# A change to a kernel

A Trainium2 kernel in raw Bass. Each change is traced through the code before it is run; then its result is given, and at the end why.

## The inputs

From the reference program:

~~~python
D_MODEL = 1024
BATCH = 1
SEQ = 2048
DEPTH = 1
CHUNK = 64
N_META = 16
HEAD_DIM = 64
N_Q_HEADS = 16
N_KV_HEADS = 2
Q_PER_KV = N_Q_HEADS // N_KV_HEADS
ATTN_WIDTH = N_Q_HEADS * HEAD_DIM
KV_WIDTH = N_KV_HEADS * HEAD_DIM
WINDOW = 128
WINDOW_CHUNKS = WINDOW // CHUNK
ROT_DIM = HEAD_DIM // 4
ROPE_THETA = 500000.0
POOL_WINDOWS = (2, 4, 8, 16)
N_POOL_GROUPS = len(POOL_WINDOWS)
POOL_WIDTH = D_MODEL
POOL_GROUP_DIM = POOL_WIDTH // N_POOL_GROUPS
MIX_WIDTH = ATTN_WIDTH + POOL_WIDTH
SPLIT_SIZES = (ATTN_WIDTH, KV_WIDTH, KV_WIDTH, ATTN_WIDTH, POOL_WIDTH, POOL_WIDTH)
IN_WIDTH = sum(SPLIT_SIZES)
SPLIT_POINTS = tuple(int(s) for s in np.cumsum(SPLIT_SIZES)[:-1])
EPS = 1e-6
NEG_INF = -1e30
kernel_name = "hymba_swa_sink_pool_hybrid"
_drawn_inputs = setup_inputs
def setup_inputs(seed: int = 0) -> dict:
    key = jax.random.key(seed)
    ks = jax.random.split(key, 9)
    f32 = jnp.float32
    x = jax.random.normal(ks[0], (BATCH, SEQ, D_MODEL), f32)
    meta_tokens = jax.random.normal(ks[1], (N_META, D_MODEL), f32)
    norm_gain = 1.0 + 0.02 * jax.random.normal(ks[2], (DEPTH, D_MODEL), f32)
    w_in = jax.random.normal(ks[3], (DEPTH, D_MODEL, IN_WIDTH), f32) * (D_MODEL ** -0.5)
    attn_sinks = jax.random.normal(ks[4], (DEPTH, N_Q_HEADS), f32)
    w_pool = jax.random.normal(ks[5], (DEPTH, N_POOL_GROUPS, POOL_GROUP_DIM, POOL_GROUP_DIM), f32) * (POOL_GROUP_DIM ** -0.5)
    pool_scale = 1.0 + 0.1 * jax.random.normal(ks[6], (DEPTH, POOL_WIDTH), f32)
    w_out = jax.random.normal(ks[7], (DEPTH, MIX_WIDTH, D_MODEL), f32) * (MIX_WIDTH ** -0.5)
    final_norm_gain = 1.0 + 0.02 * jax.random.normal(ks[8], (D_MODEL,), f32)
    return {"x": x, "meta_tokens": meta_tokens, "norm_gain": norm_gain, "w_in": w_in,
            "attn_sinks": attn_sinks, "w_pool": w_pool, "pool_scale": pool_scale,
            "w_out": w_out, "final_norm_gain": final_norm_gain}
def setup_inputs(seed=0):
    import zlib
    import numpy as np
    out = dict(_drawn_inputs(seed))
    spreads = {}
    factors = {'meta_tokens': 2.77, 'norm_gain': 5.472, 'attn_sinks': 8.0, 'final_norm_gain': 2.996}
    for name, (base, spread) in spreads.items():
        noise = np.random.default_rng([zlib.crc32(name.encode()), seed]).standard_normal(out[name].shape)
        drawn = base * np.exp(spread * noise) if base else spread * noise
        out[name] = jnp.asarray(drawn.astype(out[name].dtype))
    for name, factor in factors.items():
        out[name] = (out[name] * factor).astype(out[name].dtype)
    return out
~~~

## The kernel

This version passes the check below. Parts that the changes do not touch are left out, as marked.

~~~python
from contextlib import ExitStack
import numpy as np
import concourse.bass as bass
from concourse import mybir
F32 = mybir.dt.float32
F32R = mybir.dt.float32r
ACT = mybir.ActivationFunctionType
ALU = mybir.AluOpType
AXX = mybir.AxisListType.X
P = 128
D = 1024
KT = D // P
SEQ = 2048
META = 16
CH = 64
HD = 64
HALVES = 2
TOK = SEQ // HALVES
NTT = TOK // P
NCH = TOK // CH
TB = 512
NTB = TOK // TB
HT = 8
PT = 8
NG = 4
KEYS = META + 2 * CH
KPITCH = KEYS + META
# ... lines 28 to 33 left out
A_TILES = 2 + 2 * HT
GROUP_BLOCKS = 4
B_BLOCKS = NG * GROUP_BLOCKS
PRODUCTS = 7
C_STEPS = PRODUCTS * KT
C_BLOCKS = C_STEPS // 2
C_MID = PRODUCTS * (KT - 1)
TG = 2
# ... lines 42 to 52 stand in the diff
        arena = ctx.enter_context(nc.sbuf_tensor("arena", [P, (229344 - base - 64) // 4], F32))
        cursor = [base]
        def at(offset, name, shape, dt=F32):
            return nc.alloc_sbuf_tensor_at(name, shape, dt, offset=offset)
        def place(name, shape, dt=F32):
            size = 4 * int(np.prod(shape[1:]))
# ... lines 59 to 61 left out
        zh, zh_at = place("zh", [P, NTT, KT, P], F32R)
        zl, zl_at = place("zl", [P, NTT, KT, P], F32R)
# ... lines 64 to 66 left out
        gates, g_at = place("gates", [P, HT, TOK])
# ... lines 68 to 70 left out
        curaw = at(cu_at + 32 * D, "curaw", [P, 4, D])
        cout = at(cu_at + 48 * D, "cout", [P, 2, 2, D])
        meta_rows = at(g_at, "meta_rows", [META, D])
        qk, qk_at = place("qk", [P, NCH, 1 + HT, CH])
# ... lines 75 to 80 stand in the diff
        cursor[0] = pool_at + 16 * TOK
        cos_t = at(pool_at, "cos_t", [P, TOK])
# ... lines 83 to 88 stand in the diff
        pt, pt_at = place("pt", [P, 2, TB])
        ptm, _ = place("ptm", [P, TB], F32R)
        gsl_first, _ = place("gsl_first", [P, TB], F32R)
# ... lines 92 to 94 left out
        vm, _ = place("vm", [P, META])
        vmm, _ = place("vmm", [P, 2 * META])
        mprod, _ = place("mprod", [P, 2 * P])
# ... lines 98 to 103 stand in the diff
        gsh = at(u_at, "gsh", [P, 4, TB], F32R)
        wsum, wsum_at = place("wsum", [P, META + TOK])
        cph = at(u_at, "cph", [P, 2, 2 * 2 * P], F32R)
        cpl = at(wsum_at, "cpl", [P, 2, 2 * 2 * P], F32R)
# ... lines 108 to 123 left out
        wh, wl = wsplit[:, :, 0, :], wsplit[:, :, 1, :]
# ... lines 125 to 131 left out
        ps = ctx.enter_context(nc.psum_tensor("ps", [P, 8, TB], F32))
        OB, SPARE, PB = 4, 5, (6, 7)
        PTB, PTM = (SPARE, OB), PB[0]
        def sem(name):
            return ctx.enter_context(nc.semaphore(name))
# ... lines 137 to 145 left out
        w_in = [sem(f"w_in{i}") for i in range(2)]
        out_last = sem("out_last")
        out_done = [sem(f"out_done{i}") for i in range(TG)]
        zm_step = sem("zm_step")
        z_ssq, z_std, z_rstd, z_norm, z_t, z_hi, z_lo = (sem("z_" + n) for n in ("ssq", "std", "rstd", "norm", "t", "hi", "lo"))
        w_hi, w_lo, c_used = sem("w_hi"), sem("w_lo"), sem("c_used")
        pb_done = [sem(f"pb_done{i}") for i in range(2)]
        pb_free = [sem(f"pb_free{i}") for i in range(2)]
        rot_in, rot_sw, rot_sin, rot_cos, rot_done = (sem("rot_" + n) for n in ("in", "sw", "sin", "cos", "done"))
        v_in, v_t, v_tok = sem("v_in"), sem("v_t"), sem("v_tok")
# ... lines 156 to 158 left out
        tanh_r = sem("tanh_r")
# ... lines 160 to 170 left out
        f_ssq, f_std, f_rstd, f_out = sem("f_ssq"), sem("f_std"), sem("f_rstd"), sem("f_out")
# ... lines 172 to 175 left out
        cu_in = [sem(f"cu_in{i}") for i in range(4)]
        cp_in = [sem(f"cp_in{i}") for i in range(2)]
        cu_hi, cu_lo, cp_hi, cp_lo = sem("cu_hi"), sem("cu_lo"), sem("cp_hi"), sem("cp_lo")
# ... lines 179 to 190 stand in the diff
        BANK = [0, 4, 0, 4, 0, 4, 0]
        ANEW = [True, True, False, True, False, False, False]
        def c_bank(p, t):
            return ps[:, BANK[p] + t, :]
        def step_done(eng, h, s):
            p, k = divmod(s, KT)
            if k < KT - 1:
                eng.wait_ge(c_used, C_MID * h + (KT - 1) * p + k + 1)
            else:
                eng.wait_ge(c_done, C_ADDS * h + TPG * (p + 1))
# ... lines 201 to 207 stand in the diff
            return ps[:, 2 * kv + u // 2, u % 2 * KEYS:u % 2 * KEYS + KEYS]
        def settle(eng):
            eng.wait_ge(const_in, 32)
        def z_bank(h, t):
            if h == 0 and t < 4:
                return 4 + 2 * (t % 2)
            return (4, 6, 2, 4)[t] if t < 4 else 2 * (t % 3)
# ... lines 215 to 230 stand in the diff
        @block.sync
        def _(sp):
            def load(b, slot, src, size=1024, slot_first=False):
                if not slot_first:
                    sp.wait_ge(w_lo, b - 1)
                sp.dma_start(wraw[:, slot, 0:size], src).then_inc(w_in[slot], 16)
            def load_pool(g):
                if g >= 2:
                    sp.wait_ge(cp_lo, g - 1)
# ... lines 240 to 247 left out
            for t in range(2):
                sp.dma_start(xr[:, t, :], x[0, t]).then_inc(x_first[t], 16)
            sp.dma_start(gainn[:, :], gain_n).then_inc(gn_first, 16)
            load_pool(2)
            load_pool(3)
            for t in range(2, 4):
                sp.dma_start(xr[:, t, :], x[0, t]).then_inc(x_first[t], 16)
            load(0, 0, wa[0], slot_first=True)
            load(1, 1, wa[1], slot_first=True)
            for h in range(HALVES):
# ... lines 258 to 269 stand in the diff
                        load(block_b(h, g, 2 + r), r, wb[g, r])
                for p, (_, w_src) in enumerate(FACTORS):
                    if h == 0 and p == 2:
                        sp.wait_ge(wt_out, 16 * KT)
                    for i in range(KT // 2):
                        load(block_c(h, KT // 2 * p + i), i % 2, w_src[i])
            for t in range(TPG):
                sp.wait_ge(f_out, NTT * (HALVES - 1) + TPG + t + 1)
                there = out[HALVES - 1, t].rearrange("p (b n) -> p b n", n=TB)
# ... lines 279 to 286 left out
        def _(pool):
            gp = nc.gpsimd
# ... lines 289 to 309 left out
            for h in range(HALVES):
# ... lines 311 to 329 left out
                if h == 0:
# ... lines 331 to 341 left out
                    for kv in range(2):
                        last = gp.tensor_tensor(vmm[:, META * kv:META * kv + META], vm[:, :], cst[:, kv:kv + 1].to_broadcast([P, META]), ALU.mult)
# ... lines 344 to 351 left out
                for j in range(HT):
                    cols = slice(j % 2 * TB, j % 2 * TB + TB)
                    if j == 1:
                        pool.wait_ge(rot_done, (1 + HT) * h + 1)
                        window_keys(0, 0)
                    if h == 0:
                        if j == 0:
                            pool.wait_ge(z_t, NTT)
                            pool.wait_ge(z_norm, NTT)
# ... lines 361 to 366 stand in the diff
                        pool.wait_ge(t_in, 16 * (j + 1))
                        for i, (o, a, b) in enumerate(((b11, b12, b11), (b12, b22, b12), (b22, b22, b11), (b21, b21, b22))):
# ... lines 369 to 374 stand in the diff
                with pool.Fori(1, NCH // 2) as pair:
                    for slot in range(2):
                        window_keys(pair, slot)
                pool.wait_ge(s_done, NCH * (h + 1) + CREDIT)
# ... lines 379 to 385 stand in the diff
                    gp.dma_start(gainn[:, :], gain_n).then_inc(gn_in, 16)
                    pool.wait_ge(p_gate, PT * (h + 1))
                    load_tables(h + 1)
                for tg in (1, 0):
                    for t in range(TPG):
                        gp.dma_start(rows_in[tg][:, t, :, :], x[h, TPG * (1 - tg) + t].rearrange("p (b n) -> p b n", n=TB)).then_inc(res_in[tg], 16)
                if h + 1 < HALVES:
                    pool.wait_ge(c_used, C_MID * h + 1)
                    for t in range(TPG):
                        gp.dma_start(xr[:, t, :], x[h + 1, t]).then_inc(x_in[t], 16)
                pool.wait_ge(gs_lo, (C_STEPS - 1) * h + 4 * KT - 1)
                gp.dma_start(gainf1, gain_f.rearrange("p (b n) -> p b n", n=TB)).then_inc(gf_in, 16)
                for t in range(TPG):
                    store_row(h, 0, t)
            for tg in range(TG):
                pool.wait_ge(out_done[tg], 16 * TPG * (HALVES - tg))
# ... lines 402 to 414 stand in the diff
                return sc.activation(junk, src, ACT.Square, scale=1.0 / 32.0, accum_out=acc)
            def z_head(h, t):
                if h == 0 and t < 4:
# ... lines 418 to 421 left out
                act.wait_ge(z_ssq, NTT * h + t + 1)
                sc.activation(std[:, t % 4:t % 4 + 1], ssq[:, t % 4:t % 4 + 1], ACT.Sqrt, bias=epst).then_inc(z_std, 1)
# ... lines 424 to 427 left out
            def final_stats(h, t, spill=junk[:, :].rearrange("p (b n) -> p b n", n=TB)):
# ... lines 429 to 431 left out
                src, bias = rows[tg][i], epst
                if tg > 0:
                    act.wait_ge(f_bias, h + 1)
                    src, spill, bias = src[:, 1, :], spill[:, 1, :], f_b1[:, i:i + 1]
# ... lines 436 to 456 left out
            for h in range(HALVES):
# ... lines 458 to 527 left out
                sc.activation(vtok[:, :, :].rearrange("p m f -> p (m f)"), ps[:, 0:2, :].rearrange("p b n -> p (b n)"), ACT.Copy).then_inc(v_tok, 1)
                if h == 0:
                    act.wait_ge(vm_t, 1)
                    sc.activation(vmeta[0:32, :], ps[0:32, SPARE, 0:P], ACT.Copy)
                    sc.activation(vmeta[32:64, :], ps[0:32, SPARE, 0:P], ACT.Copy).then_inc(vm_hi, 1)
# ... lines 533 to 544 stand in the diff
                        for u in range(4):
                            i = sc.activation(probs[:, u, kv * KEYS:kv * KEYS + KEYS], score_tile(u, kv), ACT.Exp,
                                              bias=negm[:, 4 * kv + u:4 * kv + u + 1], scale=SCALE,
                                              accum_out=den[:, 4 * kv + u:4 * kv + u + 1])
                            if kv == 0 and u == 1:
# ... lines 550 to 556 stand in the diff
                        n = NCH * h + 4 * g + sub
                        def copy_out(tb):
                            if sub < 2:
                                act.wait_ge(pb_done[tb], use_b(h, g, sub) + 1)
                                if tb == 0:
                                    act.wait_ge(u_halo, (1 + PT) * h + 1 + 2 * g + sub + h)
                                sc.activation(ubuf[:, PRE + tb * TB:PRE + tb * TB + TB], ps[:, PB[tb], :], ACT.Copy).then_inc(u_in, 1)
# ... lines 564 to 570 left out
                        slot = sub % 2
# ... lines 572 to 581 left out
                        for kv in range(2):
                            sc.activation(pt[:, kv, :], ps[:, PTB[kv], :], ACT.Copy).then_inc(pt_hi, 1)
                        for u in range(4):
                            i = sc.activation(ptm[0:32, u * P:u * P + P], ps[32 * u:32 * u + 32, PTM, 0:P], ACT.Copy)
                        i.then_inc(pt_hi, 1)
                        act.wait_ge(pt_hi, 4 * n + 3)
                        sc.activation(ptm[64:96, :], ptm[0:32, :].bitcast(F32), ACT.Copy).then_inc(pt_hi, 1)
# ... lines 589 to 595 stand in the diff
                def gated_hi(s):
                    p, k = divmod(s, KT)
                    if s >= 4:
# ... lines 599 to 601 left out
                    sc.activation(gsh[:, s % 4, :], FACTORS[p][0][:, k, :], ACT.Copy).then_inc(gs_hi, 1)
                act.wait_ge(o_gate, NCH * (h + 1) + CREDIT)
# ... lines 604 to 632 left out
        def _(dve):
            ve = nc.vector
            def split_lo(b, slot, size=1024):
                dve.wait_ge(w_hi, b + 1)
                ve.tensor_tensor(wl[:, slot, 0:size], wraw[:, slot, 0:size], wh[:, slot, 0:size].bitcast(F32), ALU.subtract).then_inc(w_lo, 1)
# ... lines 638 to 695 left out
            for h in range(HALVES):
# ... lines 697 to 700 left out
                def swap(r):
                    dve.wait_ge(rot_in, 2 * r + 2)
                    hold()
                    ve.stream_shuffle(swapped[:, :], rotsrc[:, :], SWAP).then_inc(rot_sw, 1)
                    dve.wait_ge(rot_sw, r + 1)
                    ve.tensor_tensor(swapped[:, :], swapped[:, :], sin_t[:, :], ALU.mult).then_inc(rot_sin, 1)
                def rotate(r, dst):
                    dve.wait_ge(rot_sin, r + 1)
                    dve.wait_ge(rot_cos, r + 1)
                    hold()
                    ve.tensor_tensor(dst, rotsrc[:, :].rearrange("p (c t) -> p c t", t=CH),
                                     swapped[:, :].rearrange("p (c t) -> p c t", t=CH), ALU.add).then_inc(rot_done, 1)
# ... lines 713 to 715 left out
                def silu(dst, use, count, tb):
                    dve.wait_ge(tanh_r, count)
                    ve.scalar_tensor_tensor(dst, wsum[:, tb * TB:tb * TB + TB], 1.0, ps[:, PB[tb], :], ALU.add, ALU.mult).then_inc(pb_free[tb], 1)
# ... lines 719 to 749 left out
                else:
                    for t in range(TPG, NTT):
                        final_rows(h - 1, t)
# ... lines 753 to 767 stand in the diff
                        for kv in range(2):
                            empty = ps[:, 2 * kv:2 * kv + 2, 0:2 * KEYS].rearrange("p b (w s) -> p b w s", w=2)[:, :, :, CH + META * kv:2 * CH + META * kv]
                            ve.tensor_scalar(empty, empty, cst[:, 6:7], None, ALU.add).then_inc(s_mask, 1)
# ... lines 771 to 774 left out
                    ve.scalar_tensor_tensor(negm, mx, -SCALE, nsinks, ALU.mult, ALU.min).then_inc(s_negm, 1)
# ... lines 776 to 778 left out
                def attend_group(g, last):
                    for sub in range(4):
# ... lines 781 to 819 left out
                        for u in range(4):
                            i = ve.tensor_tensor(ptm[32:64, u * P:u * P + P], ps[32 * u:32 * u + 32, PTM, 0:P],
                                                 ptm[0:32, u * P:u * P + P].bitcast(F32), ALU.subtract)
                        i.then_inc(pt_lo, 1)
                        if not (last and sub == 3):
# ... lines 825 to 830 stand in the diff
                            i = 2 * g + sub - 2
                            for tb in range(NTB):
                                dve.wait_ge(pb_free[tb], FREES * h + HT + i + 1 + CREDIT)
                            ve.scalar_tensor_tensor(gates[:, HT + i, :], pooled[:, sub - 2, :], stat[:, bass.ds(56 + i, 1)],
                                                    gates[:, HT + i, :], ALU.mult, ALU.mult).then_inc(p_gate, 1)
# ... lines 836 to 843 left out
                def add_rows(p, t):
                    dve.wait_ge(c_done, C_ADDS * h + TPG * p + t + 1)
                    for tg, dh in GOES[p]:
                        there = rows_in[tg][:, t, dh, :]
# ... lines 848 to 850 left out
                for s in range(C_STEPS):
                    b = s // 2 + 1
                    if s % 2 == 0 and (b < C_BLOCKS or h + 1 < HALVES):
                        split_lo(block_c(h, b), b % 2)
                    if s + 3 < C_STEPS:
                        gated_lo(s + 3)
# ... lines 857 to 863 stand in the diff
                        dve.wait_ge(sum1, KT * h + k + 1)
                        ve.tensor_tensor(gate_half[2][:, k, :], gate_half[0][:, k, :], gate_half[2][:, k, :], ALU.subtract).then_inc(sum3, 1)
                    if p == 1 and k == 0:
                        dve.wait_ge(gs_first, h + 1)
                    if p == 1:
                        dve.wait_ge(sum3, KT * h + k + 1)
                        ve.tensor_tensor(gate_half[0][:, k, :], asum[:, k, :], gate_half[0][:, k, :], ALU.subtract).then_inc(sum2, 1)
# ... lines 871 to 897 left out
        def _(pe):
            te = nc.tensor
            def rhs_z(z, tb, k):
                return z[:, tb * (TB // P):(tb + 1) * (TB // P), k, :]
            def project_k0():
                pe.wait_ge(w_hi, block_a(h, 0) + 1)
                for pair in range(2):
                    cols = slice(2 * P * pair, 2 * P * (pair + 1))
# ... lines 906 to 912 left out
                for k in range(KT):
                    last = te.matmul(ps[:, 0, :], wh[:, 0, k * P:k * P + P], rhs_z(zl, 0, k), start=False, stop=k == KT - 1)
                last.then_inc(pb_done[0], 1)
            def project(slot, tb, k0, k1, bank=None):
                bank = tb if bank is None else bank
                for k in range(k0, k1):
                    w_h, w_l = wh[:, slot, k * P:k * P + P], wl[:, slot, k * P:k * P + P]
                    te.matmul(ps[:, PB[bank], :], w_h, rhs_z(zh, tb, k), start=k == 0, stop=False)
                    te.matmul(ps[:, PB[bank], :], w_h, rhs_z(zl, tb, k), start=False, stop=False)
                    last = te.matmul(ps[:, PB[bank], :], w_l, rhs_z(zh, tb, k), start=False, stop=k == KT - 1)
# ... lines 923 to 977 left out
            for h in range(HALVES):
# ... lines 979 to 1007 left out
                if h == 0:
                    pe.wait_ge(zm_step, 4)
                    for k in range(KT):
                        last = te.transpose(ps[:, SPARE, k * META:k * META + META], meta_rows[:, k * P:k * P + P], ident[0:META, 0:META])
# ... lines 1012 to 1031 left out
                for m in range(NTT):
                    last = te.transpose(ps[:, m // 4, (m % 4) * P:(m % 4) * P + P], wsum[:, m * P:m * P + P], ident[:, :])
                last.then_inc(v_t, 1)
                if h == 0:
                    pe.wait_ge(vmm_r, 1)
                    te.transpose(ps[0:32, SPARE, 0:P], vmm[:, :], ident[:, :]).then_inc(vm_t, 1)
                project(0, 1, 0, KT)
# ... lines 1039 to 1047 stand in the diff
                def scores(n, c):
                    pe.wait_ge(ks_in, n + 1)
                    for u in range(4):
                        for kv in range(2):
                            rows_kv = slice(kv * HD, kv * HD + HD)
                            window = slice(META * (1 - kv), META * (1 - kv) + KEYS)
                            last = te.matmul(score_tile(u, kv), qk[rows_kv, c, 1 + 2 * u:3 + 2 * u, :].rearrange("p j t -> p (j t)"),
# ... lines 1055 to 1060 stand in the diff
                        n = NCH * h + 4 * g + sub
                        slot = sub % 2
                        pe.wait_ge(w_lo, block_b(h, g, sub) + 1)
                        ut = PT * h + 2 * g + sub
                        def bank_free(tb, ahead=0):
                            if sub in (1, 2) if not ahead else sub < 2:
                                pe.wait_ge(u_in, 2 * (ut - 1 + ahead) + tb + 1)
                            else:
                                pe.wait_ge(pb_free[tb], FREES * h + HT + 2 * g + sub // 3 + (ahead if sub > 1 else 0) + CREDIT)
                        bank_free(0)
                        project(slot, 0, 0, KT)
                        if h == 0 and sub < 2:
# ... lines 1073 to 1078 stand in the diff
                        def transposes(kv):
                            for u in range(4):
                                last = te.transpose(ps[:, PTB[kv], u * P:u * P + P], probs[:, u, kv * KPITCH:kv * KPITCH + 2 * CH], ident[:, :])
                            return last
                        pe.wait_ge(p_ready, 2 * n + 2)
                        pe.wait_ge(o_gate, n + CREDIT)
# ... lines 1085 to 1102 left out
                def step(s, ts=range(TPG)):
                    p, k = divmod(s, KT)
                    slot, half = s // 2 % 2, slice(s % 2 * TB, s % 2 * TB + TB)
# ... lines 1106 to 1110 left out
                    for t in ts:
# ... lines 1112 to 1120 left out
                        w_h, w_l = wh[:, slot, half], wl[:, slot, half]
                        te.matmul(c_bank(p, t), g_h, w_h, start=ANEW[p] and k == 0, stop=False, skip_group_check=True)
                        te.matmul(c_bank(p, t), g_h, w_l, start=False, stop=False, skip_group_check=True)
                        last = te.matmul(c_bank(p, t), g_l, w_h, start=False, stop=k == KT - 1, skip_group_check=True)
# ... lines 1125 to 1137 left out
    half = HD // 4 // 2
# ... lines 1139 to 1157 left out
    cols = [np.arange(k0, k0 + P), np.arange(v0, v0 + P)]
    for j in range(HT):
        cols += [q0 + pairs[j], g0 + pairs[j]]
    wa = tiles(cols)
    cols = []
    for g in range(NG):
        cols += [np.arange(p0 + (2 * g + i) * P, p0 + (2 * g + i + 1) * P) for i in range(2)]
    wb = tiles(cols).reshape(NG, 2, P, KT * P)
    wu = np.ascontiguousarray(w[:, u0:p0].T.reshape(NG, 2, P, D))
    wp = np.ascontiguousarray(np.asarray(w_pool)[0].reshape(NG, 2, P, 2 * P).transpose(0, 2, 1, 3).reshape(NG, P, 4 * P))
    rows = np.concatenate(pairs + [HT * P + np.arange(PT * P)])
# ... lines 1169 to 1201 left out
~~~

## The check

Each version is built for the chip and then run in the instruction-level simulator with its race detector on. The run must end, and the outputs must be finite and agree with the reference within bounds. A version can fail by a data race, a semaphore race, a deadlock, NaN or inf, wrong values, a read of memory that it has not written, or a refusal by the build. The simulator fills memory that was never written with NaN and refuses most reads of bytes that still belong to an earlier tile.

## Change 1, to the kernel above

~~~diff
--- before.py
+++ after.py
@@ -42,11 +42,20 @@
 TPG = NTT // TG
 C_ADDS = PRODUCTS * TPG
 BLOCKS = A_TILES + B_BLOCKS + C_BLOCKS
+PAIR0 = 3
+NPROD = PRODUCTS * (HT - PAIR0)
+NBLK = (NPROD + 1) // 2
+EXTRA = NBLK - 2 * (HT - PAIR0)
+SKIP = 2 * (HT - PAIR0)
+assert NBLK % 2 == 0
 USES = A_TILES + B_BLOCKS
 FREES = HT + 2 * NG
 def build(nc, x, meta, wa, wu, wb, wp, wq, gain_n, gain_f, consts, ident_d, rot, rot_meta, out):
     wc = nc.dram_tensor("wc", (NG, 2, P, KT * P), F32, kind="Internal").ap()
     wt = nc.dram_tensor("wt", (4, KT // 2, P, 2 * TB), F32, kind="Internal").ap()
+    wat = nc.dram_tensor("wat", (NBLK, P, 2, TB), F32, kind="Internal").ap()
+    gd = nc.dram_tensor("gd", (HT - 1, P, TOK), F32, kind="Internal").ap()
+    za = nc.dram_tensor("za", (2, P, 4, TB), F32, kind="Internal").ap()
     ctx = ExitStack()
     with ctx:
         base = 16512
@@ -75,6 +84,9 @@
         gates = at(g_at, "gates_all", [P, HT + PT, TOK])
         rows = [[rows_in[0][:, t, :, :] for t in range(TPG)], [gates[:, NTB * t:NTB * (t + 1), 0:TB] for t in range(TPG)]]
         gainf1 = gates[:, HT - NTB:HT, TB:2 * TB]
+        s2h, s2l, s3h, s3l = (at(g_at + 8 * D * i, name, [P, 4, 4, P], F32R) for i, name in enumerate(("s2h", "s2l", "s3h", "s3l")))
+        s2f, s3f = (at(g_at + 8 * D * i, name, [P, 4, 4, P]) for i, name in ((1, "s2f"), (3, "s3f")))
+        zhf, zlf = at(zh_at, "zhf", [P, NTT, KT, P]), at(zl_at, "zlf", [P, NTT, KT, P])
         wraw, _ = place("wraw", [P, 2, 1024])
         wsplit, _ = place("wsplit", [P, 2, 2, 1024], F32R)
         pooled, pool_at = place("pooled", [P, 2, TOK])
@@ -83,6 +95,8 @@
         sin_t = at(pool_at + 4096, "sin_t", [P, TOK])
         gainn = at(pool_at + 8192, "gainn", [P, D])
         swapped = at(pool_at + 12288, "swapped", [P, TOK])
+        gstage = at(pool_at + 8192, "gstage", [P, TOK])
+        ta_g = at(pool_at + 8192, "ta_g", [P, 2, TB])
         junk = at(pool_at + 12288, "junk", [P, D])
         probs = at(pool_at + 8192, "probs", [P, 4, 2 * KEYS])
         r_at = cursor[0]
@@ -98,6 +112,9 @@
         assert cursor[0] <= r_at + 4 * 4096
         tq = at(r_at, "tq", [P, 4, TB])
         xr = at(r_at, "xr", [P, 4, D])
+        s4h, s4l = (at(r_at + 8 * D * i, name, [P, 4, 4, P], F32R) for i, name in enumerate(("s4h", "s4l")))
+        ta_q = at(r_at + 3 * 4096, "ta_q", [P, 2, TB])
+        s1f, s4f = (at(r_at + 8 * D * i, name, [P, 4, 4, P]) for i, name in enumerate(("s1f", "s4f")))
         cursor[0] = r_at + 4 * 4096
         ubuf, u_at = place("ubuf", [P, PRE + TOK])
         rotsrc = at(u_at, "rotsrc", [P, TOK])
@@ -179,12 +196,33 @@
         cm_done, cm_sb = sem("cm_done"), sem("cm_sb")
         wc_out = [sem(f"wc_out{i}") for i in range(2)]
         p_gate = sem("p_gate")
+        ta_in, ta_step, ta_out, wat_out = sem("ta_in"), sem("ta_step"), sem("ta_out"), sem("wat_out")
+        za_out, za_back = sem("za_out"), sem("za_back")
+        g_out, g_back = sem("g_out"), sem("g_back")
+        q_sum, q_hi, q_lo = sem("q_sum"), sem("q_hi"), sem("q_lo")
+        x_done, x_copy, x_gate = sem("x_done"), sem("x_copy"), sem("x_gate")
         def block_a(h, a):
             return BLOCKS * h + a
         def block_b(h, g, r):
-            return BLOCKS * h + A_TILES + GROUP_BLOCKS * g + r
+            return (BLOCKS + EXTRA) * h + A_TILES + GROUP_BLOCKS * g + r
         def block_c(h, b):
-            return BLOCKS * h + A_TILES + B_BLOCKS + b
+            return (BLOCKS + EXTRA) * h + A_TILES + B_BLOCKS + b
+        def block_s(b):
+            return BLOCKS + 2 + 2 * PAIR0 + b
+        def quarter(z, tokens, rows):
+            return z[:, 4 * tokens:4 * tokens + 4, 4 * rows:4 * rows + 4, :]
+        S_FACTORS = [(quarter(zh, 0, 0), quarter(zl, 0, 0)), (s3h, s3l), (s2h, s2l), (quarter(zh, 0, 1), quarter(zl, 0, 1)),
+                     (quarter(zh, 1, 0), quarter(zl, 1, 0)), (quarter(zh, 1, 1), quarter(zl, 1, 1)), (s4h, s4l)]
+        S_BANK = [0, 2, 0, 1, 0, 2, 0]
+        S_ANEW = [True, True, False, True, False, False, False]
+        T1_AT, T2_AT, T3_AT, T4_AT, B11_AT, B21_AT, B22_AT = 4, 2, 1, 5, 0, 3, 6
+        def gate_tile_at(h, j):
+            return gates[:, j, :] if h == 0 or j == HT - 1 else gstage[:, :]
+        def s_bank(j, i):
+            return ps[:, 3 * (j % 2) + S_BANK[i], :]
+        def wat_at(j, i):
+            q = PRODUCTS * (j - PAIR0) + i
+            return wat[q // 2, :, q % 2, :]
         gate_half = [gates[:, 0:HT, 0:TB], gates[:, HT:HT + PT, 0:TB], gates[:, 0:HT, TB:2 * TB], gates[:, HT:HT + PT, TB:2 * TB]]
         FACTORS = [(gate_half[0], wq[0]), (gate_half[1], wq[2]), (gate_half[0], wt[3]), (gate_half[2], wt[1]),
                    (asum, wt[0]), (gate_half[3], wt[2]), (gate_half[1], wq[3])]
@@ -201,7 +239,7 @@
         def use_a(h, a):
             return USES * h + a
         def use_b(h, g, r):
-            return USES * h + A_TILES + GROUP_BLOCKS * g + r
+            return (USES - SKIP) * h + A_TILES + GROUP_BLOCKS * g + r
         LAST_BLOCK = BLOCKS * HALVES - 1
         CREDIT = 1
         def score_tile(u, kv):
@@ -215,16 +253,16 @@
         def composed(eng):
             for parity in range(2):
                 eng.wait_ge(wc_out[parity], 16 * 2 * NG // 2)
-        def slot_free(eng, h, pos):
+        def slot_free(eng, h, pos, after_a=False):
             if isinstance(pos, int) and pos == 2:
                 eng.wait_ge(pb_done[0], USES * h + 2)
             elif not isinstance(pos, int) or pos > 2:
-                eng.wait_ge(pb_done[1], USES * h + pos - 1)
+                eng.wait_ge(pb_done[1], USES * h + pos - 1 - (SKIP * h if after_a else 0))
             elif h > 0:
                 slot_free_c(eng, h - 1, C_BLOCKS + pos)
         def slot_free_c(eng, h, b):
             if b < 2:
-                eng.wait_ge(pb_done[1], USES * (h + 1) + b - 1)
+                eng.wait_ge(pb_done[1], USES * (h + 1) - SKIP * h + b - 1)
             else:
                 step_done(eng, h, 2 * (b - 2) + 1)
         block = ctx.enter_context(nc.Block())
@@ -258,12 +296,53 @@
                 if h > 0:
                     for a in range(2):
                         load(block_a(h, a), a, wa[a])
-                with sp.Fori(1, A_TILES // 2) as i:
-                    for slot in range(2):
-                        load(block_a(h, 2 * i + slot), slot, wa[2 * i + slot])
+                if h == 0:
+                    with sp.Fori(1, A_TILES // 2) as i:
+                        for slot in range(2):
+                            load(block_a(h, 2 * i + slot), slot, wa[2 * i + slot])
+                else:
+                    def gates_out(j):
+                        sp.wait_ge(pb_free[0], FREES * h + j + 1 + CREDIT)
+                        sp.wait_ge(pb_free[1], FREES * h + j + 1 + CREDIT)
+                        sp.dma_start(gd[j], gstage[:, :]).then_inc(g_out, 16)
+                    for i in range(1, 1 + PAIR0):
+                        for slot in range(2):
+                            load(block_a(h, 2 * i + slot), slot, wa[2 * i + slot])
+                        if i == 1:
+                            sp.wait_ge(z_hi, NTT * HALVES)
+                            sp.wait_ge(z_lo, NTT * HALVES)
+                            for part, z in enumerate((zhf, zlf)):
+                                sp.dma_start(za[part].rearrange("p t (k c) -> p t k c", c=P), quarter(z, 1, 0)).then_inc(za_out, 16)
+                        if i >= 3:
+                            gates_out(i - 3)
+                    sp.wait_ge(ta_out, 16 * 4 * (HT - PAIR0))
+                    sp.wait_ge(wat_out, 16 * 3 * (HT - PAIR0))
+                    for b in range(NBLK):
+                        halves = min(2, NPROD - 2 * b)
+                        load(block_s(b), b % 2, wat[b, :, 0:halves, :], size=halves * TB)
+                        for j in range(HT - 1):
+                            if b == (2 * (j - PAIR0) + 5 if j < PAIR0 else (PRODUCTS * (j - PAIR0 + 2)) // 2):
+                                gates_out(j)
                 if h == 0:
                     composed(sp)
-                with sp.Fori(0, NG) as g:
+                if h > 0:
+                    for r in range(2):
+                        load(block_b(h, 0, r), r, wc[0, r])
+                    def gates_back(c):
+                        cols = slice(4 * CH * c, 4 * CH * (c + 1))
+                        sp.dma_start(gates[:, 0:HT - 1, cols], gd[:, :, cols].rearrange("j p t -> p j t")).then_inc(g_back, 16)
+                    sp.wait_ge(g_out, 16 * (HT - 1))
+                    sp.wait_ge(x_done, NPROD - PRODUCTS + T2_AT + 1)
+                    gates_back(0)
+                    sp.wait_ge(x_done, NPROD - PRODUCTS + T1_AT + 1)
+                    for part, z in enumerate((zhf, zlf)):
+                        sp.dma_start(quarter(z, 1, 0), za[part].rearrange("p t (k c) -> p t k c", c=P)).then_inc(za_back, 16)
+                    gates_back(1)
+                    for r in range(2):
+                        load(block_b(h, 0, 2 + r), r, wb[0, r])
+                    gates_back(2)
+                    gates_back(3)
+                with sp.Fori(h, NG) as g:
                     for r in range(2):
                         load(block_b(h, g, r), r, wc[g, r])
                     for r in range(2):
@@ -361,6 +440,13 @@
                         else:
                             pool.wait_ge(wt_out, 16 * j)
                         gp.dma_start(tq[:, :, :], wq[:, j // 2, :, cols].rearrange("q p n -> p q n")).then_inc(t_in, 16)
+                    if h == 0 and j >= PAIR0:
+                        if j == PAIR0:
+                            pool.wait_ge(zm_step, 4)
+                        else:
+                            pool.wait_ge(ta_out, 16 * 4 * (j - PAIR0))
+                        gp.dma_start(ta_q[:, :, :], wa[2 + 2 * j].rearrange("p (q n) -> p q n", n=TB)).then_inc(ta_in, 16)
+                        gp.dma_start(ta_g[:, :, :], wa[3 + 2 * j].rearrange("p (q n) -> p q n", n=TB)).then_inc(ta_in, 16)
                     times_cos((1 + HT) * h + 1 + j)
                     if h == 0:
                         b11, b12, b21, b22 = (tq[:, q, :] for q in range(4))
@@ -369,6 +455,18 @@
                             gp.tensor_tensor(o, a, b, ALU.subtract).then_inc(t_step, 1)
                             pool.wait_ge(t_step, 4 * j + i + 1)
                         gp.dma_start(wt[:, j // 2, :, cols].rearrange("q p n -> p q n"), tq[:, :, :]).then_inc(wt_out, 16)
+                    if h == 0 and j >= PAIR0:
+                        b12, b22, b11, b21 = (part[:, q, :] for part in (ta_g, ta_q) for q in range(2))
+                        pool.wait_ge(ta_in, 32 * (j - PAIR0 + 1))
+                        for i, (o, a, b) in enumerate(((b11, b12, b11), (b12, b22, b12), (b22, b22, b11), (b21, b22, b21))):
+                            gp.tensor_tensor(o, a, b, ALU.subtract).then_inc(ta_step, 1)
+                            pool.wait_ge(ta_step, 4 * (j - PAIR0) + i + 1)
+                        for there, part in ((T1_AT, b11), (T3_AT, b12), (T2_AT, b22), (T4_AT, b21)):
+                            gp.dma_start(wat_at(j, there), part).then_inc(ta_out, 16)
+                if h == 0:
+                    for j in range(PAIR0, HT):
+                        for there, tile, rows_half in ((B11_AT, 2 + 2 * j, 0), (B21_AT, 2 + 2 * j, 1), (B22_AT, 3 + 2 * j, 1)):
+                            gp.dma_start(wat_at(j, there), wa[tile, :, rows_half * TB:rows_half * TB + TB]).then_inc(wat_out, 16)
                 pool.wait_ge(rot_done, (1 + HT) * (h + 1))
                 gp.memset(ubuf[:, 0:PRE - META], 0.0).then_inc(u_halo, 1)
                 window_keys(0, 1)
@@ -379,7 +477,7 @@
                 pool.wait_ge(gs_hi, C_STEPS * h + 1)
                 gp.tensor_tensor(gsl_first[:, :], gates[:, 0, 0:TB], gsh[:, 0, :].bitcast(F32), ALU.subtract).then_inc(gs_first, 1)
                 pool.wait_ge(vw_in, NCH * (h + 1))
-                pool.wait_ge(pb_done[1], USES * (h + 1))
+                pool.wait_ge(pb_done[1], USES * (h + 1) - SKIP * h)
                 pool.wait_ge(o_done, NCH * (h + 1) + CREDIT)
                 gp.dma_start(gainf[:, :], gain_f).then_inc(gf_in, 16)
                 if h + 1 < HALVES:
@@ -402,13 +500,13 @@
         @block.scalar
         def _(act):
             sc = nc.scalar
-            def split_hi(h, pos, slot, size=1024):
+            def split_hi(h, pos, slot, size=1024, after_a=False):
                 if isinstance(pos, tuple):
                     b = block_c(h, *pos)
                     slot_free_c(act, h, *pos)
                 else:
-                    b = BLOCKS * h + pos
-                    slot_free(act, h, pos)
+                    b = BLOCKS * h + pos + (EXTRA * h if after_a else 0)
+                    slot_free(act, h, pos, after_a)
                 act.wait_ge(w_in[slot], 8 * (b - slot + 2))
                 sc.activation(wh[:, slot, 0:size], wraw[:, slot, 0:size], ACT.Copy).then_inc(w_hi, 1)
             def square(src, junk, acc):
@@ -533,12 +631,65 @@
                 def tanh(use, tb):
                     act.wait_ge(pb_done[tb], use + 1)
                     sc.activation(wsum[:, tb * TB:tb * TB + TB], ps[:, PB[tb], :], ACT.Tanh, scale=0.5).then_inc(tanh_r, 1)
-                with act.Fori(0, HT) as j:
+                def pair_a(j, split_next):
                     split_hi(h, 3 + 2 * j, 1)
                     to_rotary(h, 2 + 2 * j, (1 + HT) * h + 1 + j)
-                    split_hi(h, 4 + 2 * j, 0)
+                    split_next(j)
                     for tb in range(NTB):
                         tanh(use_a(h, 3 + 2 * j), tb)
+                def split_s(b):
+                    if b < 2:
+                        act.wait_ge(pb_done[1], USES * h + 2 * PAIR0 + 1 + b)
+                    else:
+                        act.wait_ge(x_done, min(2 * b - 2, NPROD))
+                    size = min(2, NPROD - 2 * b) * TB if b < NBLK else 2 * TB
+                    act.wait_ge(w_in[b % 2], 8 * (block_s(b) - b % 2 + 2))
+                    sc.activation(wh[:, b % 2, 0:size], wraw[:, b % 2, 0:size], ACT.Copy).then_inc(w_hi, 1)
+                def sum_hi(dst, src, count):
+                    act.wait_ge(q_sum, count)
+                    sc.activation(dst, src[:, :, :, :], ACT.Copy).then_inc(q_hi, 1)
+                def to_pair(j, half):
+                    return qk[:, half * NCH // 2:(half + 1) * NCH // 2, 1 + j, :]
+                def chunks(bank):
+                    return bank.rearrange("p (c t) -> p c t", t=CH)
+                if h == 0:
+                    with act.Fori(0, HT) as j:
+                        pair_a(j, lambda j: split_hi(h, 4 + 2 * j, 0))
+                else:
+                    for j in range(PAIR0):
+                        pair_a(j, lambda j: split_hi(h, 4 + 2 * j, 0) if j + 1 < PAIR0 else split_s(0))
+                        if j == PAIR0 - 2:
+                            sum_hi(s3h[:, :, :, :], s3f, 5)
+                            sum_hi(s2h[:, :, :, :], s2f, 6)
+                    split_s(1)
+                    for q in range(NPROD):
+                        jj, i = divmod(q, PRODUCTS)
+                        j = PAIR0 + jj
+                        if i < 3:
+                            act.wait_ge(x_done, q + 1)
+                            if i == 1:
+                                act.wait_ge(g_out, 16 * j)
+                                sc.activation(gate_tile_at(h, j)[:, TB:2 * TB], s_bank(j, i), ACT.Copy).then_inc(x_copy, 1)
+                            else:
+                                sc.activation(to_pair(j, i // 2), chunks(s_bank(j, i)), ACT.Copy).then_inc(x_copy, 1)
+                        if i in (4, 6):
+                            tb = 1 if i == 4 else 0
+                            if i == 4:
+                                act.wait_ge(x_gate, jj + 1)
+                            else:
+                                act.wait_ge(x_done, q + 1)
+                            act.wait_ge(pb_free[tb], FREES * h + j + CREDIT)
+                            src = gate_tile_at(h, j)[:, TB:2 * TB] if i == 4 else s_bank(j, i)
+                            sc.activation(wsum[:, tb * TB:tb * TB + TB], src, ACT.Tanh, scale=0.5).then_inc(tanh_r, 1)
+                        if q % 2 == 1 and (q + 1) // 2 + 1 <= NBLK:
+                            split_s((q + 1) // 2 + 1)
+                        if q == 1:
+                            act.wait_ge(za_out, 32)
+                            act.wait_ge(pb_done[1], USES * h + 2 * PAIR0 + 2)
+                            sum_hi(quarter(zh, 1, 0), s1f, 8)
+                        if q == 2:
+                            act.wait_ge(q_lo, 3)
+                            sum_hi(s4h[:, :, :, :], s4f, 8)
                 def exponents(n):
                     act.wait_ge(s_negm, n + 1)
                     for kv in range(2):
@@ -550,7 +701,14 @@
                                 act.wait_ge(s_sarg, n + 1)
                                 sc.activation(esink, sarg, ACT.Exp)
                         i.then_inc(s_exp, 1)
-                split_hi(h, A_TILES + 1, 1)
+                if h == 0:
+                    split_hi(h, A_TILES + 1, 1)
+                else:
+                    split_s(NBLK + 1)
+                if h == 0:
+                    act.wait_ge(ta_out, 16 * 4 * (HT - PAIR0))
+                else:
+                    act.wait_ge(g_out, 16 * (HT - 1))
                 exponents(NCH * h)
                 def attend_group(g, last):
                     for sub in range(4):
@@ -589,7 +747,7 @@
                         copy_out(1)
                         if not (last and sub == 3):
                             exponents(n + 1)
-                            split_hi(h, A_TILES + GROUP_BLOCKS * g + sub + 2, sub % 2)
+                            split_hi(h, A_TILES + GROUP_BLOCKS * g + sub + 2, sub % 2, after_a=True)
                 with act.Fori(0, NG - 1) as g:
                     attend_group(g, False)
                 attend_group(NG - 1, True)
@@ -753,15 +911,89 @@
                 if h == 0:
                     dve.wait_ge(vm_hi, 1)
                     ve.tensor_tensor(vmeta[64:96, :], ps[0:32, SPARE, 0:P], vmeta[0:32, :].bitcast(F32), ALU.subtract).then_inc(vm_done, 1)
-                with dve.Fori(0, HT) as j:
+                def pair_a(j, sums=((), (), ())):
                     split_lo(block_a(h, 3 + 2 * j), 1)
                     swap((1 + HT) * h + 1 + j)
+                    for part in sums[0]:
+                        part()
                     split_lo(block_a(h, 4 + 2 * j), 0)
                     rotate((1 + HT) * h + 1 + j, qk[:, :, 1 + j, :])
-                    if h > 0:
-                        dve.wait_ge(out_done[1], 16 * TPG * h)
+                    for part in sums[1]:
+                        part()
+                    if h > 0 and j > 0:
+                        dve.wait_ge(g_out, 16 * j)
                     for tb in range(NTB):
-                        silu(gates[:, j, tb * TB:tb * TB + TB], use_a(h, 3 + 2 * j), (2 * HT + 2 * PT) * h + 2 * j + tb + 1, tb)
+                        silu(gates[:, j, tb * TB:tb * TB + TB] if h == 0 else gstage[:, tb * TB:tb * TB + TB], use_a(h, 3 + 2 * j), (2 * HT + 2 * PT) * h + 2 * j + tb + 1, tb)
+                    for part in sums[2]:
+                        part()
+                def q_f(tokens, rows, dst):
+                    ve.tensor_tensor(dst[:, :, :, :], quarter(zhf, tokens, rows), quarter(zlf, tokens, rows), ALU.add).then_inc(q_sum, 1)
+                def q_op(count, dst, a, b, op):
+                    dve.wait_ge(q_sum, count)
+                    ve.tensor_tensor(dst[:, :, :, :], a[:, :, :, :], b[:, :, :, :], op).then_inc(q_sum, 1)
+                def q_low(count, dst, full, high):
+                    dve.wait_ge(q_hi, count)
+                    ve.tensor_tensor(dst, full[:, :, :, :], high.bitcast(F32), ALU.subtract).then_inc(q_lo, 1)
+                def s_sums_first():
+                    dve.wait_ge(z_t, NTT * HALVES)
+                    q_f(1, 1, s1f)
+                    dve.wait_ge(out_done[1], 16 * TPG * h)
+                    q_f(1, 0, s3f)
+                s_sums = [
+                    s_sums_first,
+                    lambda: q_op(2, s1f, s3f, s1f, ALU.add),
+                    lambda: q_f(0, 0, s2f),
+                    lambda: q_op(4, s3f, s2f, s3f, ALU.subtract),
+                    lambda: q_op(5, s2f, s1f, s2f, ALU.subtract),
+                    lambda: q_f(0, 1, s4f),
+                    lambda: q_op(7, s4f, s4f, s2f, ALU.subtract),
+                    lambda: q_low(1, s3l[:, :, :, :], s3f, s3h[:, :, :, :]),
+                    lambda: q_low(2, s2l[:, :, :, :], s2f, s2h[:, :, :, :]),
+                ]
+                def chunks(bank):
+                    return bank.rearrange("p (c t) -> p c t", t=CH)
+                if h == 0:
+                    with dve.Fori(0, HT) as j:
+                        pair_a(j)
+                else:
+                    SUMS = [((0,), (1,), (2, 3)), ((4,), (5,), (6,)), ((7,), (8,), ())]
+                    for j in range(PAIR0):
+                        pair_a(j, [[s_sums[i] for i in places] for places in SUMS[j]])
+                    split_lo(block_s(1), 1)
+                    for q in range(NPROD):
+                        jj, i = divmod(q, PRODUCTS)
+                        j = PAIR0 + jj
+                        r = (1 + HT) * h + 1 + j
+                        if i == 0 and jj > 0:
+                            rotate(r - 1, qk[:, :, j, :])
+                        if i in (3, 5):
+                            half = i // 4
+                            dve.wait_ge(x_done, q + 1)
+                            dve.wait_ge(x_copy, 3 * jj + 2 * half + 1)
+                            ve.tensor_tensor(chunks(rotsrc[:, half * TB:half * TB + TB]), chunks(s_bank(j, i)),
+                                             qk[:, half * NCH // 2:(half + 1) * NCH // 2, 1 + j, :], ALU.add).then_inc(rot_in, 1)
+                            if half:
+                                swap(r)
+                        if i == 4:
+                            dve.wait_ge(x_done, q + 1)
+                            dve.wait_ge(x_copy, 3 * jj + 2)
+                            there = gate_tile_at(h, j)[:, TB:2 * TB]
+                            ve.tensor_tensor(there, s_bank(j, i), there, ALU.add).then_inc(x_gate, 1)
+                        if q % 2 == 1 and (q + 1) // 2 + 1 <= NBLK:
+                            split_lo(block_s((q + 1) // 2 + 1), ((q + 1) // 2 + 1) % 2, min(2, max(NPROD - 2 * ((q + 1) // 2 + 1), 0) or 2) * TB)
+                        if i == 6:
+                            there = gate_tile_at(h, j)[:, TB:2 * TB]
+                            dve.wait_ge(x_gate, jj + 1)
+                            for tb, full in ((1, there), (0, s_bank(j, i))):
+                                dve.wait_ge(tanh_r, (2 * HT + 2 * PT) * h + 2 * j + 2 - tb)
+                                ve.scalar_tensor_tensor(gate_tile_at(h, j)[:, tb * TB:tb * TB + TB], wsum[:, tb * TB:tb * TB + TB], 1.0, full,
+                                                        ALU.add, ALU.mult).then_inc(pb_free[tb], 1)
+                        if q == 2:
+                            dve.wait_ge(za_out, 32)
+                            q_low(3, quarter(zl, 1, 0), s1f, quarter(zh, 1, 0))
+                        if q == 3:
+                            q_low(4, s4l[:, :, :, :], s4f, s4h[:, :, :, :])
+                    rotate((1 + HT) * h + HT, qk[:, :, HT, :])
                 def maxima(n, first=False):
                     dve.wait_ge(s_done, n + 1 + CREDIT)
                     if first:
@@ -825,6 +1057,8 @@
                             maxima(n + 1)
                         gate_tile(1)
                         dve.wait_ge(o_done, n + 1 + CREDIT)
+                        if h > 0 and sub == 0:
+                            dve.wait_ge(g_back, 16 * g + 16)
                         gslice = gates[:, 0:HT, bass.ds((4 * g + sub) * CH, CH)]
                         ve.scalar_tensor_tensor(gslice, ps[:, OB, :].rearrange("p (j t) -> p j t", t=CH), 0.5, gslice, ALU.mult, ALU.mult).then_inc(o_gate, 1)
                         if sub >= 2:
@@ -857,7 +1091,7 @@
                     p, k = divmod(s, KT)
                     if p == 0:
                         if k == 0:
-                            dve.wait_ge(pb_done[1], USES * (h + 1))
+                            dve.wait_ge(pb_done[1], USES * (h + 1) - SKIP * h)
                             dve.wait_ge(o_gate, NCH * (h + 1) + CREDIT)
                             dve.wait_ge(p_gate, PT * (h + 1))
                         ve.tensor_tensor(asum[:, k, :], gate_half[2][:, k, :], gate_half[3][:, k, :], ALU.add).then_inc(sum1, 1)
@@ -1039,9 +1273,39 @@
                 def gate_tile(j):
                     tile_a(3 + 2 * j, 1, lambda tb: pe.wait_ge(rot_in, 2 * ((1 + HT) * h + 1 + j) + tb + 1))
                 gate_tile(0)
-                with pe.Fori(1, HT) as j:
+                def pair_a(j):
                     tile_a(2 + 2 * j, 0, lambda tb: pe.wait_ge(pb_free[tb], FREES * h + j + CREDIT))
                     gate_tile(j)
+                if h == 0:
+                    with pe.Fori(1, HT) as j:
+                        pair_a(j)
+                else:
+                    for j in range(1, PAIR0):
+                        pair_a(j)
+                    pe.wait_ge(v_tok, HALVES)
+                    pe.wait_ge(f_ssq, NTT * HALVES - NTT)
+                    for q in range(NPROD):
+                        jj, i = divmod(q, PRODUCTS)
+                        j = PAIR0 + jj
+                        pe.wait_ge(w_lo, block_s(q // 2) + 1)
+                        if i == 0 and jj > 1:
+                            pe.wait_ge(pb_free[0], FREES * h + j - 1 + CREDIT)
+                        if i == 1 and jj > 1:
+                            pe.wait_ge(rot_in, 2 * ((1 + HT) * h + j))
+                        if i in (2, 4, 5):
+                            pe.wait_ge(x_copy, 3 * jj + {2: 1, 4: 3, 5: 2}[i])
+                        if i == 6:
+                            pe.wait_ge(x_gate, jj + 1)
+                        if jj == 0 and i in (1, 2, 4, 6):
+                            pe.wait_ge(q_lo, {1: 1, 2: 2, 4: 3, 6: 4}[i])
+                        z_h, z_l = S_FACTORS[i]
+                        for k in range(4):
+                            at_w = (q % 2 * 4 + k) * P
+                            w_h, w_l = wh[:, q // 2 % 2, at_w:at_w + P], wl[:, q // 2 % 2, at_w:at_w + P]
+                            te.matmul(s_bank(j, i), w_h, z_h[:, :, k, :], start=S_ANEW[i] and k == 0, stop=False, skip_group_check=True)
+                            te.matmul(s_bank(j, i), w_h, z_l[:, :, k, :], start=False, stop=False, skip_group_check=True)
+                            last = te.matmul(s_bank(j, i), w_l, z_h[:, :, k, :], start=False, stop=k == 3, skip_group_check=True)
+                        last.then_inc(x_done, 1)
                 if h == 0:
                     pe.wait_ge(km_done, 2)
                     pe.wait_ge(vm_done, 1)
@@ -1055,6 +1319,9 @@
                                              kw[rows_kv, window], start=True, stop=True)
                     last.then_inc(s_done, 1)
                 pe.wait_ge(rot_done, (1 + HT) * (h + 1))
+                if h > 0:
+                    for tb in range(NTB):
+                        pe.wait_ge(pb_free[tb], FREES * h + HT + CREDIT)
                 scores(NCH * h, 0)
                 def attend_group(g, last_group):
                     for sub in range(4):
@@ -1073,6 +1340,8 @@
                             pe.wait_ge(m_ev, 2 + 2 * g + sub)
                             project_meta(slot)
                         bank_free(1)
+                        if h > 0 and g == 0 and sub == 0:
+                            pe.wait_ge(za_back, 32)
                         project(slot, 1, 0, SOFTMAX_STEPS)
                         if h == 0 and sub < 2:
                             turn_meta(2 + 2 * g + sub)
~~~

### Trace

**Step 1. Hunks in order.**
- Constants: PAIR0=3, NPROD=7·5=35, NBLK=18, EXTRA=18−10=8, SKIP=10. New DRAM tensors are `wat`, `gd` and `za`.
- SBUF views: `s2h/s2l/s3h/s3l` over `gates`; `s4h/s4l` and `ta_q` over the `r_at` region; `gstage` and `ta_g` at `pool_at + 8192`.
- New semaphores; changed block and use counters; the product table, banks and `wat_at`.
- `slot_free` and `slot_free_c` subtract SKIP in half 1.
- SP: half 1 loads six more A tiles, then 18 product blocks, saves and restores gates through `gd`, and saves and restores a z quarter through `za`.
- Pool: in half 0, j=3..7, it forms weight combinations and stores them in `wat`.
- ACT and DVE: pairs 3..7 of half 1 are assembled from products in `s_bank`; sums S1..S4 are formed.
- PE: the 35-product loop, waits before `scores`, and a `za_back` wait.

**Step 2. Do the block numbers join up?** BLOCKS=18+16+28=62. In half 1 the A tiles 0..7 are blocks 62..69. `block_s(b)`=70+b gives 70..87, and `block_b(1,0,0)`=70+18=88. The slot is b%2 throughout, so parity holds. `load` waits `w_lo` ≥ b−1, which means block b−2 is split. `w_in[slot]` waits 8·(b−slot+2): for block 70 this is 576=36·16, and blocks 0,2,..,70 are 36 loads. It closes.

**Step 3. Slot reuse of `wh`.** `split_s(0)` waits `pb_done[1]` ≥ 34+6+1=41, which is tile 6 done. `split_s(1)` waits 42, tile 7. b=2 waits `x_done` ≥ 2 (products 0,1); b=10 waits 18 (products 16,17); b=18 waits 34; b=19 waits min(36,35)=35. The first `after_a` split at pos 20 waits 34+19−10=43, and `use_b(1,0,0)`+1=24+18+1=43. Half 1 now has 8+16=24 uses, so the total is 58=68−10, as the Pool and DVE waits say.

**Step 4. The odd last block.** b=17 has `halves`=1, so 512 columns are loaded. ACT splits 512, and DVE's `max(35-34,0)`=1 also gives 512. For b=18 the expression falls to 2, so 1024. PE's q=34 reads half 0 only. The unwritten half of `wat[17]` is never read. The source is [P,`halves`,512] against a two-dimensional destination; element counts agree, and nothing printed shows a refusal.

**Step 5. PSUM banks.** j=3 uses 3,4,5 and j=4 uses 0,1,2, clear of 6,7. In a pair, bank A takes i=0,2,4,6, B takes i=3, C takes i=1,5. Can PE write A while ACT copies it? i=2 waits `x_copy` ≥ 3jj+1, i=4 waits 3jj+3, i=6 waits `x_gate` ≥ jj+1. C: i=5 waits 3jj+2. For j=5 the reuse of A waits `pb_free[0]` ≥ 16+4+1, pair 3 done; C waits `rot_in` ≥ 2(9+5)=28, which is pair 3's second `rot_in` (r=13, 2r+2). The reads at i=6 are ordered by `tanh_r`: ACT reads A, then DVE waits 2j+2. No collision.

**Step 6. `start` flags.** The Trainium skill's PSUM page states that a first matmul clears the bank's bits and later ones without it add. `S_ANEW` is true for i=0,1,3 only at k=0, so A accumulates products 0,2,4,6 and C accumulates 1,5.

**Step 7. Which left factors?** With A(tokens, rows): `s_sums` give s1f = A22, s3f = A21, s1f = A21+A22 (S1), s2f = A11, s3f = A11−A21 (S3), s2f = S1−A11 (S2), s4f = A12−S2 (S4). `S_FACTORS` is then A11, S3, S2, A12, S1 (written over `quarter(zh,1,0)` after `za_out` 32), A22, S4. A21 is not used directly by a product, and the quarter is saved in `za` and restored, so the overwrite is harmless.

**Step 8. Which right factors?** Pool loads tile 2+2j (query) into `ta_q` and 3+2j (gate) into `ta_g`, so B11,B21 are query rows and B12,B22 gate rows. The tuples are `(b11, b12, b11), (b12, b22, b12), (b22, b22, b11), (b21, b22, b21)` with `ALU.subtract`, first minus second operand, as `gsl_first` = gates − gsh shows. Results: T1=B12−B11; T3=B22−B12; T2=B22−T1; last, b21 = T2−B21. Each op waits `ta_step`, so the values are the intended ones. The older unit in the same loop forms its last factor from `(b21, b21, b22)`, B21−T2, the opposite sign.

**Step 9. Does some later line take up that sign?** Position 5 is T4_AT: C holds S3·T3 + A22·(T2−B21). At i=5, half=5//4=1, DVE computes `chunks(s_bank(j, i))` + `qk[...]` with `ALU.add`, where `qk` holds U2 = A11·B11 + S2·T2 copied at i=2. Expand U2 + S3·T3:
A11·B11 + (A21+A22−A11)(B22−B12+B11) + (A11−A21)(B22−B12) = A21·B11 + A22·(B22−B12+B11) = A21·B11 + A22·T2.
The wanted query block is A21·B11 + A22·B21, so A22·(B21−T2) must be added. The code adds A22·(T2−B21), giving A21·B11 + A22·(2·T2−B21). The error is 2·A22·(T2−B21). No subtract appears on that path, in PE, ACT or DVE.

**Step 10. The other three outputs.** i=3: A12·B21 + A11·B11, right. i=4: U2+S1·T1 plus the stored S3·T3 is A21·B12+A22·B22, right; the copy of C was taken at i=1, before product 5. i=6: U2+S1·T1+S4·B22 is A11·B12+A12·B22, right. Only queries of pairs 3..7, tokens 512..1023 of half 1, are wrong. They are rotated, enter `scores`, and change softmax and output for those tokens by an amount of the signal's own size.

**Step 11. Buffers.** `gates[:, 7, :]` lies over the top of `s3l`; its first write at j=7 follows `x_done` of i=1, S3's last use. `gates_back(0)` waits the last S2 product, and `gstage` reuse waits `g_out` ≥ 16·j, with one store outstanding each time. `probs` over `ta_g` waits `ta_out` 320. Whether `ta_q` touches the left-out placements near `r_at` cannot be seen.

**Step 12. `g_back`.** SP issues four `gates_back` DMAs on one semaphore with no completion wait between them, and DVE waits 16, 32, 48, 64. The skill's DMA page warns that increments of two DMAs in flight can together fill such a count. Taken alone, waits 16, 32 and 48 are therefore weak: pieces of a later copy may satisfy them. Whether that is met depends on how the checker treats one queue.

**Step 13. Weighing.** The counters, banks and slots trace clean. The sign of the fourth weight combination is wrong on every schedule, finite, and large. The shared `g_back` count is a lesser risk. The forecast is a run that ends with finite outputs disagreeing with the reference in the second half's later tokens.

Verdict before the run: it gives wrong values (chance of passing: 3 in 100).

### Result

The version read memory that it had not written, or went out of bounds.

~~~text
RuntimeError: Attempt to read data for sbuf tensor zhf_69 (id: 27) accessed memory that's potentially conflicting with
  - zh_49 (line 65, 
~~~

## Trying a fix

The message, cut after "line 65", refuses a read through `zhf_69` of bytes that `zh_49` still owns. Change 1 places `zhf` and `zlf` at `zh_at` and `zl_at`; the values were written through `zh` and `zl`, and nothing writes through the aliases before `q_f` or the `za_out` stores read them. The restore would cause the reverse conflict for PE. A repair needs F32 views of the owning tensors, for which `bitcast(F32)` serves reads and restore alike; one definition covers every use. A further fault is mended, step 9's sign; step 12's `g_back` waits are raised as a precaution. Later copies are ordered neither after DVE's smaller wait nor after its counted increments; DVE is made to wait for all four, and the copies move ahead of loads that depend on further splits.

~~~diff
--- before.py
+++ after.py
@@ -87,5 +87,5 @@
         s2h, s2l, s3h, s3l = (at(g_at + 8 * D * i, name, [P, 4, 4, P], F32R) for i, name in enumerate(("s2h", "s2l", "s3h", "s3l")))
         s2f, s3f = (at(g_at + 8 * D * i, name, [P, 4, 4, P]) for i, name in ((1, "s2f"), (3, "s3f")))
-        zhf, zlf = at(zh_at, "zhf", [P, NTT, KT, P]), at(zl_at, "zlf", [P, NTT, KT, P])
+        zhf, zlf = zh[:, :, :, :].bitcast(F32), zl[:, :, :, :].bitcast(F32)
         wraw, _ = place("wraw", [P, 2, 1024])
         wsplit, _ = place("wsplit", [P, 2, 2, 1024], F32R)
@@ -339,8 +339,8 @@
                         sp.dma_start(quarter(z, 1, 0), za[part].rearrange("p t (k c) -> p t k c", c=P)).then_inc(za_back, 16)
                     gates_back(1)
+                    gates_back(2)
+                    gates_back(3)
                     for r in range(2):
                         load(block_b(h, 0, 2 + r), r, wb[0, r])
-                    gates_back(2)
-                    gates_back(3)
                 with sp.Fori(h, NG) as g:
                     for r in range(2):
@@ -459,5 +459,5 @@
                         b12, b22, b11, b21 = (part[:, q, :] for part in (ta_g, ta_q) for q in range(2))
                         pool.wait_ge(ta_in, 32 * (j - PAIR0 + 1))
-                        for i, (o, a, b) in enumerate(((b11, b12, b11), (b12, b22, b12), (b22, b22, b11), (b21, b22, b21))):
+                        for i, (o, a, b) in enumerate(((b11, b12, b11), (b12, b22, b12), (b22, b22, b11), (b21, b21, b22))):
                             gp.tensor_tensor(o, a, b, ALU.subtract).then_inc(ta_step, 1)
                             pool.wait_ge(ta_step, 4 * (j - PAIR0) + i + 1)
@@ -1059,5 +1059,5 @@
                         dve.wait_ge(o_done, n + 1 + CREDIT)
                         if h > 0 and sub == 0:
-                            dve.wait_ge(g_back, 16 * g + 16)
+                            dve.wait_ge(g_back, 16 * 4)
                         gslice = gates[:, 0:HT, bass.ds((4 * g + sub) * CH, CH)]
                         ve.scalar_tensor_tensor(gslice, ps[:, OB, :].rearrange("p (j t) -> p j t", t=CH), 0.5, gslice, ALU.mult, ALU.mult).then_inc(o_gate, 1)
~~~

Reads and the restore now name `zh` and `zl`, so ownership never changes, and the address and element size stay the same. The query sum gets A22·(B21−T2). All four `g_back` copies need only earlier products and stores, so waiting for 64 adds no cycle. Risks are a build refusal of an F32 DMA into a tensor that float32r matmuls read, and a clash of `ta_q` with left-out placements. A pass is about even. Chance of passing: 50 in 100.

The patched version failed with a data race.

~~~text
RaceCondition: Single-core race (core 0)
WRITE(rotsrc_97) without proper synchronization with prior op READ(rotsrc_97) which is DVE instruction #728, but this WRITE is only synchronized with DVE instructions through #726.
Prior Instruction I-3736 : DVE TensorTensor out=[dt.float32@qk_61_set+320:[[9216, 128], [576, 16], [1, 64]]] in=[dt.float32@rotsrc_97_set:[[1024, 128], [1, 1024]], dt.float32@swapped_75_set:[[1024, 128], [1, 1024]]] op=AluOpType.add  update:S[rot_done]++1
Current Instruction I-3741 : DVE TensorTensor wait:S[x_copy]>=7 out=[dt.float32@rotsrc_97_set:[[1024, 128], [1, 512]]] in=[dt.float32@ps_set+2048:[[4096, 128], [1, 512]], dt.float32@qk_61_set+384:[[9216, 128], [576, 8], [1, 64]]] op=AluOpType.add  update:S[rot_in]++1
~~~

### A second try, on top of the first

The run shows the first fault gone: no read conflict is left, and the simulator now gets to a data race that it hid. The current instruction waits `x_copy` ≥ 7, so 3·jj + 2·half + 1 gives jj=2, half=0: pair 5 at i=3, where DVE adds `s_bank` to `qk` into `rotsrc`. The prior one is `rotate(r - 1, ...)` at i=0, which reads all 1024 columns of `rotsrc` and increments `rot_done`. Program order is all that parts the two; the write is ordered only after DVE instruction 726, not 728. A repair must wait for that read's completion. After rotation r−1 the count is r, since the first half's nine and the key's precede. The wait before both half writes covers every pair, and through DVE's order the later shuffle into `swapped`.

~~~diff
--- before.py
+++ after.py
@@ -971,4 +971,5 @@
                             dve.wait_ge(x_done, q + 1)
                             dve.wait_ge(x_copy, 3 * jj + 2 * half + 1)
+                            dve.wait_ge(rot_done, r)
                             ve.tensor_tensor(chunks(rotsrc[:, half * TB:half * TB + TB]), chunks(s_bank(j, i)),
                                              qk[:, half * NCH // 2:(half + 1) * NCH // 2, 1 + j, :], ALU.add).then_inc(rot_in, 1)
~~~

Rotation r−1 is issued at i=0, or in the preceding ordinary pair when jj=0, so the wait for r cannot block itself and orders the write after the read. No count changes. What remains is later code that the run had not reached: the `gates` and z restores, the attention after them, and the final numbers. The restore into `zh` was already accepted by the build, which makes a pass more likely than not. Chance of passing: 62 in 100.

The patched version passed the check.

The run confirms that the two patches together pass; the patched version was not run on a chip. They cure the refusal, the sign and the race. The `rot_done` wait at i=5 repeats i=3's. Waiting for 64 also puts DVE's first gate update in the attention behind the later `gates` copies. No run tested that hunk or the sign hunk alone. The first forecast's "need only earlier products and stores" is false: loads of `block_b(h, 0, r)`, which wait on `w_lo`, precede the copies.

## Why change 1 failed

The rule that decides the first fault is the stated check: most reads of bytes still belonging to an earlier tile are refused, this one among them. It goes by tensor name, even where address and shape agree. Before the change no `zhf` or `zlf` existed.

The bytes addressed under `.bitcast(F32)` are identical. SP's printed waits on `z_hi` and `z_lo` order its read after the producers. `s_sums_first` waits only on `z_t` before its first sum, but it stands after `swap` of pair 0, whose `rot_in` wait follows a projection that read `zh` and `zl`. The bodies of `tile_a` and `to_rotary` are left out. So far as the printed lines show, only the checker objects to this fault, and the new view answers the check without changing the bytes read.

The rule of the second fault is the race detector's: a compute instruction's write over bytes that an earlier compute instruction of the same engine read needs a wait, direct or through other instructions, or an explicit drain, that orders it after that read's completion. Before the change DVE did not write `rotsrc` in the printed pair code.

The trace in hindsight. Step 1's list of SBUF views is incomplete: it omits `zhf, zlf`. Step 7 then traced `s_sums` as algebra and took for granted that `quarter(zhf, 1, 1)` could be read because `zh` held the values. Step 11 checked other overlays and asked neither under which name these bytes were written nor what orders DVE's new writes of `rotsrc` after `rotate`. Step 13's forecast of a run that ends with finite outputs was therefore false. The existing code showed the accepted form of the view: `wh[:, slot, 0:size].bitcast(F32)` and `gsh[:, 0, :].bitcast(F32)`.

The sign in steps 8 and 9 is a real further fault by the algebra: `(b21, b22, b21)` gives T2−B21 where B21−T2 is needed. The patched version has `(b21, b21, b22)`. It ranked behind the refusal, which stops the run before any output is compared.

Step 12's early waits on the shared `g_back` never came up in a message. The patched version waits for the full 64, which is sound by the rule on counts, but no run shows that the simulator would have refused the smaller waits.

To carry over. When a change adds an `at(...)` view over live data only to read it in another dtype, look for a write under that new name before its first read; in this case `.bitcast(F32)` on the tensor that wrote the bytes was accepted and the alias was refused. When a change makes an engine write a buffer that the same engine reads just before, as DVE does with `rotsrc`, look for a wait that orders the write after that read, on the read's own count or on one that can only follow it.
